# A change to a kernel

A Trainium2 kernel in raw Bass. Each change is traced through the code before it is run; then its result is given, and at the end why.

## The inputs

From the reference program:

~~~python
D_MODEL = 1024
BATCH = 1
SEQ = 512
DEPTH = 1
CHUNK = 64
Q_BLOCK = 128
ROPE_THETA = 500000.0
EPS = 1e-6
NEG = -1e30
MLA_HEADS = 8
MLA_Q_LORA = 384
MLA_KV_LORA = 256
MLA_NOPE = 64
MLA_ROPE = 32
MLA_V = 64
DSA_HEADS = 8
DSA_HEAD_DIM = 64
DSA_ROT = DSA_HEAD_DIM // 4
IDX_HEADS = 8
IDX_DIM = 64
IDX_ROT = IDX_DIM // 4
DSA_TOPK_MAX = 256
N_GROUPS = 8
EXPERTS_PER_GROUP = 4
N_EXPERTS = N_GROUPS * EXPERTS_PER_GROUP
EXPERT_FF = 256
TOPK_IN_GROUP = 2
IN_SIZES = (
    MLA_Q_LORA,
    MLA_KV_LORA,
    MLA_ROPE,
    DSA_HEADS * DSA_HEAD_DIM,
    DSA_HEADS * DSA_HEAD_DIM,
    DSA_HEADS * DSA_HEAD_DIM,
    IDX_HEADS * IDX_DIM,
    IDX_DIM,
    IDX_HEADS,
    D_MODEL,
    D_MODEL,
)
IN_WIDTH = sum(IN_SIZES)
N_META = 16
CONV_WIDTH = D_MODEL
CONV_KERNEL = 31
RWKV_HEAD = 64
RWKV_HEADS = D_MODEL // RWKV_HEAD
RWKV_WIDTH = RWKV_HEADS * RWKV_HEAD
DECAY_LORA = 64
ICLR_LORA = 64
GATE_LORA = 160
D_FF = 2816
FFN_KERNEL = 3
ALPHA = (2.0 * DEPTH) ** 0.25
def setup_inputs(seed=0):
    out = dict(first_inputs(seed))
    for name, value in second_inputs(seed + 1).items():
        if name != "x":
            out[name + "_2"] = value
    return out
def setup_inputs(seed=0):
    import zlib
    import numpy as np
    out = dict(_drawn_inputs(seed))
    spreads = {}
    factors = {'mla_q_norm_g': 2.944, 'b_router_group': 2.857, 'b_router_expert': 3.609}
    for name, (base, spread) in spreads.items():
        noise = np.random.default_rng([zlib.crc32(name.encode()), seed]).standard_normal(out[name].shape)
        drawn = base * np.exp(spread * noise) if base else spread * noise
        out[name] = __import__('jax').numpy.asarray(drawn.astype(out[name].dtype))
    for name, factor in factors.items():
        out[name] = (out[name] * factor).astype(out[name].dtype)
    return out
~~~

## The kernel

This version passes the check below. Parts that the changes do not touch are left out, as marked.

~~~python
from contextlib import ExitStack
import numpy as np
import concourse.bass as bass
from concourse import mybir
F32 = mybir.dt.float32
F32R = mybir.dt.float32r
ALU = mybir.AluOpType
ACT = mybir.ActivationFunctionType
AX = mybir.AxisListType.X
P = 128
D = 1024
KD = D // P
T1 = 512
META = 16
T2 = T1 + META
RING = 4
# ... lines 17 to 32 left out
SLAB_COUNTS = [
# ... lines 34 to 38 left out
    ("g_up", 2), ("gate_b", 8), ("rw_out", 8), ("w_o2", 8), ("ffn_up", 2 * NF), ("ffn_down", NF),
]
SLAB0, _n = {}, 0
for _name, _c in SLAB_COUNTS:
    SLAB0[_name] = _n
# ... lines 44 to 49 left out
    ("norm_mix_g", 8), ("mla_q_norm_g", 3), ("mla_kv_norm_g", 2), ("norm_ffn_g", 8), ("final_norm_g", 8),
    ("ln_in_g", 8), ("ln_in_b", 8), ("b_gate", 16), ("conv_dw", 8 * TAPS), ("conv_dw_b", 8),
    ("conv_ln_g", 8), ("conv_ln_b", 8), ("mu", 27), ("w0", 8), ("a0", 8), ("k_k", 8), ("k_a", 8),
    ("r_k", 8), ("lnx_g", 8), ("lnx_b", 8), ("ln1_g", 8), ("ln1_b", 8), ("ffn_dw", 3 * 2 * NF),
    ("ln2_g", 8), ("ln2_b", 8), ("router", 8 * 40), ("w_i", 64), ("meta", 8 * META),
]
PCOL, _n = {}, 0
for _name, _c in PARAM_COLS:
    PCOL[_name] = _n
    _n += _c
N_PARAMS = _n
CONST0 = [("ident", P), ("mean1024", P), ("ones64", P), ("mean64", P), ("eps", 4)]
# ... lines 62 to 68 stand in the diff
        out[name] = n
        n += c
    return out, n
C0, N0 = offsets(CONST0)
C1, N1 = offsets(CONST1)
C2, N2 = offsets(CONST2)
EPS_RMS, EPS_LN, EPS_GN = 0, 1, 2
def shape_constants():
    f = np.float32
    eye = np.eye(P, dtype=f)
    blk = np.kron(np.eye(2, dtype=f), np.ones((64, 64), f))
    c0 = np.zeros((P, N0), f)
    c0[:, C0["ident"]:][:, :P] = eye
    c0[:, C0["mean1024"]:][:, :P] = 1.0 / D
    c0[:, C0["ones64"]:][:, :P] = blk
    c0[:, C0["mean64"]:][:, :P] = blk / 64
    c0[:, C0["eps"]:][:, :4] = np.array([1e-6, 1e-5, 64e-5, 0], f)
    c1 = np.zeros((P, N1), f)
    c1[:, C1["mean384"]:][:, :P] = f(1.0 / QL)
    c1[:, C1["mean256"]:][:, :P] = f(1.0 / KVL)
    def rotation(starts, rot):
        half = rot // 2
        m, cos, sin = np.zeros((P, P), f), np.ones((P, T1), f), np.zeros((P, T1), f)
        inv = (f(500000.0) ** (-np.arange(half, dtype=f) * f(2.0) / f(rot))).astype(f)
        ang = (np.arange(T1, dtype=f)[:, None] * inv[None, :]).astype(f)
        for s in starts:
            for i in range(half):
                m[s + i + half, s + i] = -1.0
                m[s + i, s + i + half] = 1.0
                for r in (s + i, s + i + half):
                    cos[r], sin[r] = np.cos(ang[:, i]), np.sin(ang[:, i])
# ... lines 100 to 104 left out
        c1[:, C1["sin" + name]:][:, :T1] = sin
    c1[0:64, C1["causal"] + T1 - 64:C1["causal"] + T1] = NEG
    c1[:, C1["rev8"]:][:, :8] = np.arange(8, 0, -1)
    c1[:, C1["rev32"]:][:, :32] = np.arange(32, 0, -1)
    c1[:, C1["before"]:][:, :P] = np.arange(P)[:, None] < np.arange(P)[None, :]
    c1[:, C1["ones"]:][:, :P] = 1.0
    c1[:, C1["iota"]:][:, :P] = np.arange(P)
    c2 = np.zeros((P, N2), f)
    s, t = np.arange(P)[:, None], np.arange(P)[None, :]
    for l in range(6):
        b = 1 << l
        c2[:, C2["levels"] + l * P:][:, :P] = (s // (2 * b) == t // (2 * b)) & (s // b % 2 == 0) & (t // b % 2 == 1)
# ... lines 117 to 122 stand in the diff
    k, n = w.shape
    kt, nt = -(-k // P), -(-n // width)
    full = np.zeros((kt * P, nt, P), w.dtype)
    padded = np.zeros((kt * P, nt * width), w.dtype)
    padded[:k, :n] = w
    full[:, :, :width] = padded.reshape(kt * P, nt, width)
    b = full.reshape(kt, P, nt, P).transpose(2, 0, 1, 3).reshape(nt * kt, P, P)
    pad = -b.shape[0] % 8
    if pad:
        b = np.concatenate([b, np.zeros((pad, P, P), w.dtype)])
    return b.reshape(-1, 8, P, P).transpose(0, 2, 1, 3).reshape(-1, P, 8 * P)
def rows512(w):
    pad = -w.shape[0] % 256
    w = np.concatenate([w, np.zeros((pad, w.shape[1]), w.dtype)]) if pad else w
    return w.reshape(-1, 2, P, 512).transpose(0, 2, 1, 3).reshape(-1, P, 1024)
def lay_out(a):
    w_in, w2 = a["w_in"][0], a["w_in_2"][0]
    o = np.cumsum([0, QL, KVL, ROPE_D, 512, 512, 512, 512, HD, HEADS, D, D])
    part = [w_in[:, o[i]:o[i + 1]] for i in range(11)]
    c = 2 * D
    s = {"c_q": blocks(part[0]), "c_kv": blocks(part[1]),
         "k_r": blocks(w_in[:, o[2] - 64:o[3]], width=96),
         "q_b": blocks(part[3]), "k_b": blocks(part[4]), "v_b": rows512(part[5]),
         "q_i": blocks(part[6]), "k_i": blocks(np.concatenate([part[7], part[7]], 1)),
# ... lines 147 to 157 left out
         "wa_up": np.concatenate([a["w_decay_up_2"][0], a["a_up_2"][0]])[None],
# ... lines 159 to 192 left out
    c0, c1, c2 = shape_constants()
# ... lines 194 to 199 left out
def halves(t):
    return [(0, t)] if t <= 512 else [(0, t // 2), (t // 2, t)]
def fold(ap, t):
    return ap.rearrange("p (h w) -> p h w", h=len(halves(t)))
def program(nc, x_t, slabs, moe_slabs, params_d, router_bias, const0, const1, const2, out):
    top = ExitStack()
    with top:
        count = [0]
        def sem(name):
            count[0] += 1
            return top.enter_context(nc.semaphore(name))
        def sbt(ctx, name, shape, dt=F32):
            return ctx.enter_context(nc.sbuf_tensor(name, shape, dt))
# ... lines 213 to 216 left out
        acc = [top.enter_context(nc.psum_tensor(f"acc{j}", [P, 2, 512], F32)) for j in range(4)]
        ring = [sbt(top, f"ring{j}", [P, 1024]) for j in range(RING)]
        par = sbt(top, "par", [P, N_PARAMS])
        c0 = sbt(top, "c0", [P, N0])
        slab_in = [sem(f"slab_in{j}") for j in range(RING)]
        slab_used = sem("slab_used")
        chains = {e: [sem(f"{e}_chain"), 0] for e in ("dve", "act", "pool")}
        def link(e, eng, ins):
            c = chains[e]
            c[1] += 1
            ins.then_inc(c[0], 1)
            eng.wait_ge(c[0], c[1])
        def k0(name, n=P, at=0):
            return c0[:, C0[name] + at:C0[name] + at + n]
        def pcol(name, k, rows=P):
            return par[0:rows, PCOL[name] + k:PCOL[name] + k + 1]
        def A(j, t, rows=P, r0=0):
            n = len(halves(t))
            return acc[j][r0:r0 + rows, 0:n, 0:t // n]
# ... lines 236 to 241 left out
        def load_slabs(sp, name=None):
# ... lines 243 to 247 left out
            for n in range(issued[0], stop):
                if n - RING in split_rank:
                    sp.wait_ge(lo_made, split_rank[n - RING] + 1)
                elif n >= RING:
                    sp.wait_ge(*freed_by[n - RING])
                sp.dma_start(ring[n % RING][:, :], slabs[n]).then_inc(slab_in[n % RING], 16)
            issued[0] = stop
        def slab_wait(pe, n):
            pe.wait_ge(slab_in[n % RING], 16 * (n // RING + 1))
# ... lines 257 to 266 left out
        class Weights:
# ... lines 268 to 272 left out
            def act(self, act, n):
# ... lines 274 to 278 left out
                slab_wait(act, n)
                if n - self.depth >= self.first:
                    act.wait_ge(*freed_by[n - self.depth])
                nc.scalar.activation(self.hi[n % self.depth][:, :], ring[n % RING][:, :], ACT.Copy).then_inc(hi_made, 1)
            def pool(self, pool, n):
                pool.wait_ge(hi_made, split_rank[n] + 1)
                nc.gpsimd.tensor_tensor(self.lo[n % self.depth][:, :], ring[n % RING][:, :],
                                        self.hi[n % self.depth][:, :].bitcast(F32), ALU.subtract).then_inc(lo_made, 1)
# ... lines 287 to 305 left out
        class Operand:
# ... lines 307 to 312 left out
            def act(self, act, first=0, end=None):
                for k in range(first, end or self.kt):
                    nc.scalar.activation(self.hi[:, k, :], self.x(k), ACT.Copy).then_inc(x_hi, 1)
            def dve(self, dve):
                for k in range(self.kt):
                    dve.wait_ge(x_hi, self.base + k + 1)
                    nc.vector.tensor_tensor(self.lo[:, k, :], self.x(k), self.hi[:, k, :].bitcast(F32),
                                            ALU.subtract).then_inc(x_lo, 1)
# ... lines 321 to 334 left out
        def pe_tiles(pe, w, name, kt, nt, x, t, ready, freed, rows=P, first=0, slots=4):
            n_blocks = nt * kt
            for i in range(nt):
# ... lines 338 to 340 left out
                for k in range(kt):
                    b = i * kt + k
                    n, at = SLAB0[name] + b // 8, b % 8 * P
                    if w is None:
                        if b % 8 == 0:
                            slab_wait(pe, n)
                        pairs = [(ring[n % RING], x(k))]
                    else:
                        if b % 8 == 0:
                            hi, lo = w.wait(pe, n)
# ... lines 351 to 365 left out
        norm_sems = [sem("norm_" + n) for n in ("summed", "centred", "squared", "sq_used", "rooted", "scaled")]
        norm_base = [0] * len(norm_sems)
        def normalize(tag, src, dst, kt, t, mean, gain, bias=None, eps=EPS_RMS, func=None):
            centre = bias is not None
            summed, centred, squared, sq_used, rooted, scaled = norm_sems
            b_ = {id(s): norm_base[i] for i, s in enumerate(norm_sems)}
            for i, n in enumerate((1, kt, kt, kt, 1, kt)):
                norm_base[i] += n if centre or norm_sems[i] not in (summed, centred, scaled) else 0
            wait = lambda eng, s, n: eng.wait_ge(s, b_[id(s)] + n)
            with ExitStack() as ctx:
                sq = [sbt(ctx, f"{tag}_sq{i}", [P, t]) for i in range(4)]
                std = sbt(ctx, tag + "_std", [P, t])
                rstd = sbt(ctx, tag + "_rstd", [P, t])
                with block() as b:
                    @b.tensor
                    def _(pe):
# ... lines 382 to 387 left out
                        for k in range(kt):
                            wait(pe, squared, k + 1)
# ... lines 390 to 394 left out
                    def _(act):
                        for k in range(kt):
                            if centre:
                                wait(act, centred, k + 1)
                            if k >= 4:
                                wait(act, sq_used, k - 3)
                            nc.scalar.activation(sq[k % 4][:, :], (dst if centre else src)(k),
                                                 ACT.Square).then_inc(squared, 1)
                        wait(act, sq_used, kt)
                        nc.scalar.activation(fold(std[:, :], t), A(1, t), ACT.Sqrt,
                                             bias=k0("eps", 1, eps)).then_inc(rooted, 1)
                        if centre:
                            for k in range(kt):
                                wait(act, scaled, k + 1)
                                nc.scalar.activation(dst(k), dst(k), func or ACT.Identity, scale=gain(k),
                                                     bias=bias(k))
                    @b.vector
                    def _(dve):
                        if centre:
                            wait(dve, summed, 1)
                            for k in range(kt):
                                nc.vector.tensor_tensor(fold(dst(k), t), fold(src(k), t), A(0, t),
                                                        ALU.subtract).then_inc(centred, 1)
# ... lines 418 to 457 left out
        def attention_part(att, xt, h, k1):
# ... lines 459 to 474 left out
            with ExitStack() as px, block() as b:
# ... lines 476 to 479 left out
                def _(pe):
                    i = 0
                    for name, n in SLAB_COUNTS[:9]:
                        pe_tiles(pe, w, name, KD, n, hx, T1, tile_ready, tile_out,
                                 rows=96 if name == "k_r" else P, first=i)
                        i += n
                    pe.wait_ge(tile_out, i)
                    for k in range(KD):
                        n = SLAB0["v_b"] + k // 2
                        if k % 2 == 0:
                            hi, lo = w.wait(pe, n)
# ... lines 491 to 504 left out
                def _(act):
                    w.begin(act, ["c_q"], hx)
                    def take(i):
                        name, d, f = dests[i]
                        act.wait_ge(tile_ready, i + 1)
                        rows = 96 if name == "k_r" else P
# ... lines 511 to 534 left out
            with block() as b:
# ... lines 536 to 550 left out
                def _(act):
                    for i in range(16):
                        act.wait_ge(up_ready, i + 1)
                        d, rows = (qa, 96) if i < 8 else (ka, 64)
# ... lines 555 to 565 left out
            with ExitStack() as rx, block() as b:
                prod = [sbt(rx, f"rope_prod{i}", [P, T1]) for i in range(2)]
                @b.tensor
                def _(pe):
                    for i, (x, kind) in enumerate(rope_tiles):
                        rows = 96 if kind else P
# ... lines 572 to 577 left out
                def _(dve):
                    for i, (x, kind) in enumerate(rope_tiles):
                        rows = 96 if kind else P
# ... lines 581 to 589 left out
                def _(pool):
                    for i, (x, kind) in enumerate(rope_tiles):
                        rows = 96 if kind else P
# ... lines 593 to 601 left out
            with ExitStack() as ix, block() as b:
# ... lines 603 to 623 left out
                def _(dve):
                    for u, (qt, hd) in enumerate(units):
# ... lines 626 to 630 left out
                        else:
                            dve.wait_ge(rel_used, u)
                            ins = nc.vector.scalar_tensor_tensor(out=s[:, :], in0=rel[u % 4][:, 0:nk], scalar=w,
# ... lines 634 to 711 left out
        def attend(tag, q, key, v, bias, scale, o):
            s_ready, s_out, probs, scaled, pt_ready, pt_out, o_ready, o_out = attend_sems
# ... lines 714 to 810 left out
        def route(h, k1, h_hi, h_lo, comb, rank, passes):
            logits_ready, biased, hot_made, ranked = sem("rt_logits"), sem("rt_biased"), sem("rt_hot"), sem("rt_ranked")
            shifted, exped, paired, exped2 = sem("rt_shifted"), sem("rt_exped"), sem("rt_paired"), sem("rt_exped2")
            turned, rounded, parted = sem("rt_turned"), sem("rt_rounded"), sem("rt_parted")
            with ExitStack() as rx, block() as b:
# ... lines 816 to 847 left out
                            nc.tensor.matmul(acc[0][:, 0, 8 * tok:8 * tok + 8], k1("before" if t == tok else "ones"),
                                             hot[:, t, :], start=(t == 0), stop=(t == tok))
# ... lines 850 to 853 left out
                def _(dve):
# ... lines 855 to 867 left out
                    def first_best(x, top, n, rev, tmp, best, signal=None):
# ... lines 869 to 872 left out
                        ins = v.tensor_tensor(best, tmp, bc(9, n), ALU.is_equal)
# ... lines 874 to 922 left out
        def experts(mx, xt, h, k1):
# ... lines 924 to 936 left out
            scattered, added, moved_on = sem("scattered"), sem("moe_added"), sem("moved_on")
            bank = lambda i: acc[i // 2][:, i % 2, :]
            SCAT = [2, 3, 7]
            with ExitStack() as ex, block() as b:
# ... lines 941 to 981 left out
                def _(pe):
# ... lines 983 to 997 left out
                            mm = nc.tensor.transpose(bank(7)[:, t * P:(t + 1) * P], gm[:, t, :].bitcast(F32), k0("ident"))
                        mm.then_inc(onehot_t, 1)
                    def body(n, g):
# ... lines 1001 to 1003 left out
                        def gate_up(e):
                            if e >= 2:
                                pe.wait_ge(hid_made, n * 4 + e - 1)
                            for i in range(4):
                                hi, lo = slab(number["gate_up", e, i])
# ... lines 1009 to 1021 left out
                                mm = nc.tensor.transpose(bank(4)[:, f * P:(f + 1) * P], hid[e % 2][:, f * P:(f + 1) * P], k0("ident"))
                            mm.then_inc(hid_turned, 1)
                        def down(e):
# ... lines 1025 to 1027 left out
                            for f in range(2):
                                hi, lo = slab(number["down", e, f])
# ... lines 1030 to 1113 left out
                def _(dve):
                    tt = nc.vector.tensor_tensor
# ... lines 1116 to 1119 left out
                    def slots(n):
                        for i in range(2):
                            dve.wait_ge(g_hi, n * 2 + i + 1)
                            at = slice(512 * i, 512 * i + 512)
                            tt(hg[1][:, at], bank(5 + i), hg[0][:, at].bitcast(F32), ALU.subtract).then_inc(g_lo, 1)
                    def body(n, g):
# ... lines 1126 to 1137 left out
                        def turn(e):
                            dve.wait_ge(hid_hi, n * 4 + e + 1)
                            tt(hidt[e % 2][1][:, :], bank(4)[:, 0:FF], hidt[e % 2][0][:, :].bitcast(F32),
                               ALU.subtract).then_inc(hid_lo, 1)
# ... lines 1142 to 1158 left out
                        for i in range(2):
                            dve.wait_ge(y_hi, n * 2 + i + 1)
                            at = slice(512 * i, 512 * i + 512)
                            tt(ys[1][:, at], bank(2 + i), ys[0][:, at].bitcast(F32), ALU.subtract).then_inc(y_lo, 1)
                        slots(n + 1)
                        for k in range(KD):
                            dve.wait_ge(scattered, n * KD + k + 1)
                            tt(xt[:, k, :], xt[:, k, :], bank(SCAT[k % 3]), ALU.add).then_inc(added, 1)
                        rests(22, 24)
                    def next_pass(ps):
# ... lines 1169 to 1171 left out
                        nc.vector.tensor_scalar(rank[:, :, :], rank[:, :, :], -float(P), None, ALU.add).then_inc(moved_on, 1)
# ... lines 1173 to 1178 left out
        def second_block(h):
            with ExitStack() as sx:
                c2 = sbt(sx, "c2", [P, N2])
                def k2(name, n=P, at=0):
                    return c2[:, C2[name] + at:C2[name] + at + n]
                ht = lambda k: h[:, k, :]
                const2_in, meta_in = sem("const2_in"), sem("meta_in")
                with block() as b:
                    @b.sync
                    def _(sp):
                        sp.dma_start(c2[:, :], const2).then_inc(const2_in, 16)
# ... lines 1190 to 1199 left out
        def mixers(rx, h, k2):
            spilled = sem("spilled")
            wa, xg = sbt(rx, "wa", [P, T2]), sbt(rx, "xg", [P, 2, T2])
            r, k, v = (sbt(rx, n, [P, KD, T2]) for n in ("rw_r", "rw_k", "rw_v"))
            with ExitStack() as cx:
# ... lines 1205 to 1210 left out
                with ExitStack() as gx, block() as b:
# ... lines 1212 to 1229 left out
                    def _(dve):
                        hx.dve(dve)
                        nc.vector.memset(cp[:, :, 0:TAPS - 1], 0.0)
                        for i in range(8):
                            dve.wait_ge(glu_sig, i + 1)
                            nc.vector.tensor_tensor(fold(cp[:, i, TAPS - 1:], T2), fold(sg[i % 2][:, :], T2),
                                                    A(2 * i % 4, T2), ALU.mult).then_inc(glu_out, 2)
# ... lines 1237 to 1248 left out
                N_MIX = len(rw_dest)
                SLOTS = 2
                csum = lambda q: A(2 + q % 2, T2)
                with ExitStack() as tx, block() as b:
# ... lines 1253 to 1262 left out
                    def _(act):
                        act.wait_ge(zeroed, 4)
                        def take(i):
                            act.wait_ge(rw_ready, i + 1)
                            if i >= N_MIX:
                                act.wait_ge(conv_done, i - N_MIX + 1)
                                act.wait_ge(rw_out, i)
                                nc.scalar.activation(fold(y1(i - N_MIX), T2), A(i % SLOTS, T2), ACT.Sigmoid,
                                                     bias=pcol("b_gate", i - N_MIX)).then_inc(rw_out, 1)
# ... lines 1272 to 1278 left out
                    def _(pool):
                        nc.gpsimd.tensor_scalar(keep[:, :], par[:, o_mu:o_mu + 27], -1.0, 1.0, ALU.mult,
                                                ALU.add).then_inc(zeroed, 1)
# ... lines 1282 to 1285 left out
                    def _(dve):
# ... lines 1287 to 1289 left out
                        def conv(n):
# ... lines 1291 to 1296 left out
                            else:
                                d = fold(cv[:, q, :], T2) if j == TAPS - 1 else csum(q)
                                ins = nc.vector.scalar_tensor_tensor(out=d, in0=x, scalar=tap(q, j), in1=csum(q),
# ... lines 1300 to 1304 left out
                        def mix(i):
                            dve.wait_ge(rw_shifted, i + 1)
                            nc.vector.scalar_tensor_tensor(out=fold(rw_dest[i], T2), in0=A(i % SLOTS, T2), scalar=keep[:, i:i + 1],
                                                           in1=fold(sh[i % 3][:, 0:T2], T2), op0=ALU.mult, op1=ALU.add).then_inc(rw_out, 1)
# ... lines 1309 to 1321 left out
                normalize("lnconv", lambda q: cv[:, q, :], lambda q: cv[:, q, :], KD, T2, k0("mean1024"),
                          lambda q: pcol("conv_ln_g", q), lambda q: pcol("conv_ln_b", q), EPS_LN, ACT.Silu)
                ya_out, ya_done = sem("ya_out"), sem("ya_done")
                with ExitStack() as px, block() as b:
# ... lines 1326 to 1336 left out
                    def _(dve):
                        vx.dve(dve)
                        for i in range(8):
                            dve.wait_ge(ya_out, i + 1)
                            nc.vector.tensor_tensor(fold(y1(i), T2), fold(y1(i), T2), A(i % 4, T2),
# ... lines 1342 to 1344 left out
                        w.all_pool(pool, ["conv_out"])
                    @b.sync
                    def _(sp):
                        load_slabs(sp, "conv_out")
                        sp.dma_start(h_d, h[:, :, :]).then_inc(spilled, 16)
                        sp.wait_ge(ya_done, 8)
                        sp.dma_start(y_d, cp[:, :, 0:T2]).then_inc(spilled, 16)
                        sp.wait_ge(spilled, 32)
            with ExitStack() as wx:
                lw, a = sbt(wx, "rw_lw", [P, KD, T2]), sbt(wx, "rw_a", [P, KD, T2])
                xt = sbt(wx, "scratch", [P, KD, T1])
                kk = h
# ... lines 1357 to 1363 stand in the diff
            with block() as b:
                @b.scalar
                def _(act):
                    nc.scalar.activation(wa[0:64, :], wa[0:64, :], ACT.Tanh).then_inc(tanhed, 1)
                    for i in range(16):
                        act.wait_ge(up_ready, i + 1)
                        d, name = (lw, "w0") if i % 2 == 0 else (a, "a0")
                        nc.scalar.activation(fold(d[:, i // 2, :], T2), A(i % 4, T2), ACT.Sigmoid,
                                             bias=pcol(name, i // 2)).then_inc(up_read, 1)
                @b.tensor
                def _(pe):
                    pe.wait_ge(tanhed, 1)
                    n = SLAB0["wa_up"]
                    slab_wait(pe, n)
                    for i in range(16):
# ... lines 1379 to 1381 left out
                        for s, (lo, hi) in enumerate(halves(T2)):
                            mm = nc.tensor.matmul(acc[i % 4][:, s, 0:hi - lo], ring[n % RING][r0:r0 + 64, i // 2 * P:i // 2 * P + P],
                                                  wa[r0:r0 + 64, lo:hi], start=True, stop=True)
# ... lines 1385 to 1392 left out
            with ExitStack() as nx, block() as b:
                sq = [xt[:, 2 * i:2 * i + 2, :].rearrange("p a t -> p (a t)")[:, 0:T2] for i in range(4)]
                root = [sbt(nx, f"kk_root{i}", [P, T2]) for i in range(2)]
                scr = sbt(nx, "key_scr", [P, T2])
                omk = sbt(nx, "omk", [P, KD])
                @b.vector
                def _(dve):
# ... lines 1400 to 1403 left out
                    for i in range(8):
# ... lines 1405 to 1410 left out
                        nc.vector.tensor_tensor(kk[:, i, :], kk[:, i, :], root[i % 2][:, :], ALU.mult).then_inc(normed, 1)
                def root_of(act, i):
# ... lines 1413 to 1415 left out
                    nc.scalar.activation(fold(root[i % 2][:, :], T2), A(i % 4, T2), ACT.Sqrt).then_inc(kk_root, 1)
                @b.scalar
                def _(act):
                    for i in range(8):
# ... lines 1420 to 1422 left out
                        nc.scalar.activation(sq[i % 4], kk[:, i, :], ACT.Square).then_inc(kk_sq, 1)
# ... lines 1424 to 1433 left out
                            mm = nc.tensor.matmul(acc[i % 4][:, s, 0:hi - lo], k0("ones64"), sq[i % 4][:, lo:hi],
                                                  start=True, stop=True)
# ... lines 1436 to 1438 left out
            with ExitStack() as nx, block() as b:
# ... lines 1440 to 1443 left out
                def _(dve):
                    def scan(i):
                        link("dve", dve, nc.vector.tensor_scalar(lw[:, i, :], lw[:, i, :], -float(np.exp(-0.5)), None, ALU.mult))
                        nc.vector.tensor_tensor_scan(lw[:, i, :], k2("resets", T2), lw[:, i, :], 0.0, ALU.mult,
                                                     ALU.add).then_inc(scanned, 1)
# ... lines 1449 to 1464 left out
                def _(act):
                    for i in range(8):
# ... lines 1467 to 1470 left out
                        nc.scalar.activation(eu[i % 2][:, :], lw[:, i, :], ACT.Exp).then_inc(e_up, 1)
                        nc.scalar.activation(ed[i % 2][:, :], lw[:, i, :], ACT.Exp, scale=-1.0).then_inc(e_dn, 1)
# ... lines 1473 to 1482 left out
        def recurrence(xt, wa, r, k, v, kk, a, o, wc, k2):
# ... lines 1484 to 1531 left out
            with ExitStack() as nx, block() as b:
# ... lines 1533 to 1548 left out
                def _(pe):
                    mmul = nc.tensor.matmul
                    chunk0 = 0
                    for ti, (t0, n, chunks, nl) in enumerate(tiles):
# ... lines 1553 to 1560 left out
                        for bp in range(2):
                            def gram(m, p):
                                rows = slice(64 * p, 64 * p + 64)
# ... lines 1564 to 1626 left out
                        for j, (c0_, cn) in enumerate(chunks):
# ... lines 1628 to 1630 left out
                            for q in range(8):
                                for p in range(2):
                                    rows = slice(64 * p, 64 * p + 64)
# ... lines 1634 to 1638 left out
                            heads = lambda q: [(p, 64 * (2 * q + p), bank(2)[64 * p:64 * p + 64, q * 64:q * 64 + 64]) for p in range(2)]
# ... lines 1640 to 1645 left out
                        for half in range(2):
                            for q in range(4 * half, 4 * half + 4):
# ... lines 1648 to 1654 left out
                                for j, (c0_, cn) in enumerate(chunks):
                                    for p in range(2):
                                        rows = slice(64 * p, 64 * p + 64)
# ... lines 1658 to 1662 left out
                def _(act):
                    cp_ = lambda d, s_: nc.scalar.activation(d, s_, ACT.Copy)
                    for ti, (t0, n, chunks, nl) in enumerate(tiles):
# ... lines 1666 to 1668 left out
                        for bp in range(2):
# ... lines 1670 to 1677 left out
                            for p in range(2):
                                after(act, ti, "pe", "ug", bp, p)
                                rows = slice(64 * p, 64 * p + 64)
# ... lines 1681 to 1687 left out
                def _(dve):
                    tt = nc.vector.tensor_tensor
                    link("dve", dve, nc.vector.memset(S[0][:, :, :], 0.0))
                    chunk0 = 0
                    for ti, (t0, n, chunks, nl) in enumerate(tiles):
# ... lines 1693 to 1722 left out
                        for j, (c0_, cn) in enumerate(chunks):
                            after(dve, ti, "pe", "u", j)
                            cr = slice(c0_, c0_ + cn)
                            for p in range(2):
                                ins = tt(uv[cr, :, p, :], uv[cr, :, p, :], bank(p)[cr, :].rearrange("p (q t) -> p q t", q=8), ALU.add)
# ... lines 1728 to 1731 left out
                            link("dve", dve, tt(sn[:, :, :], s[:, :, :], bank(2).rearrange("p (q t) -> p q t", q=8), ALU.add))
                            did(tt(sn[:, :, :], sn[:, :, :], wc[:, :, cg:cg + 1].to_broadcast([P, 8, 64]), ALU.mult),
# ... lines 1734 to 1737 left out
                def _(pool):
                    tt = nc.gpsimd.tensor_tensor
                    for ti, (t0, n, chunks, nl) in enumerate(tiles):
                        for bp in range(2):
                            def off_diagonal(l, p):
                                did(tt(OT[l % 2][p][0:n, :, 0:n], at[p][0:n, :, 0:n], mask(k2("levels", P, l * P), n), ALU.mult),
                                    ti, "pool", "ot", bp, l, p)
                            for p in range(2):
                                after(pool, ti, "dve", "gram", bp, p, 0)
                                if bp or ti:
                                    after(pool, *((ti, "pe", "ug", 0, p) if bp else (ti - 1, "pe", "ug", 1, p)))
                                off_diagonal(1, p)
                            for p in range(2):
                                d = MT[p][0:n, :, 0:n]
                                link("pool", pool, tt(d, at[p][0:n, :, 0:n], mask(k2("levels"), n), ALU.mult))
                                did(tt(d, d, mask(k0("ident"), n), ALU.add), ti, "pool", "mt", bp, p)
                            for l in range(2, nl):
                                for p in range(2):
                                    if l > 2:
# ... lines 1757 to 1800 stand in the diff
                def _(act):
                    nc.scalar.activation(xg[:, :, :], xg[:, :, :], ACT.Sigmoid).then_inc(sig, 1)
                    for i in range(8):
                        act.wait_ge(centred, i + 1)
# ... lines 1805 to 1844 stand in the diff
                    load_slabs(sp, "g_up")
        def merge(h, y, gb, o):
            back = sem("unspilled")
            g_ready, g_out, o_ready, o_out, y_done = (sem("mg_" + n) for n in ("g_ready", "g_out", "o_ready", "o_out", "y_done"))
            with ExitStack() as px, block() as b:
                hx = Operand(px, "mg", KD, T2)
                w = Weights(px, "mg")
                hx.start(lambda q: h[:, q, :])
                @b.sync
                def _(sp):
                    sp.dma_start(h[:, :, :], h_d).then_inc(back, 16)
                    sp.wait_ge(back, 16)
# ... lines 1857 to 1863 left out
                def _(act):
                    act.wait_ge(back, 16)
                    w.begin(act, ["gate_b"], hx)
                    def take(i):
                        act.wait_ge(g_ready, i + 1)
                        nc.scalar.activation(fold(gb[:, i, :], T2), A(i % 4, T2), ACT.Sigmoid,
                                             bias=pcol("b_gate", 8 + i)).then_inc(g_out, 1)
# ... lines 1871 to 1877 left out
            with ExitStack() as px, block() as b:
# ... lines 1879 to 1896 left out
                def _(pool):
# ... lines 1898 to 1900 left out
                    for i in range(8):
# ... lines 1902 to 1904 left out
                        nc.gpsimd.tensor_tensor(y[:, i, :], y[:, i, :], gb[:, i, :], ALU.add).then_inc(y_done, 1)
# ... lines 1906 to 1910 left out
            with ExitStack() as px, block() as b:
# ... lines 1912 to 1922 left out
                def _(dve):
                    yx.dve(dve)
                    for i in range(8):
                        dve.wait_ge(w_ready, i + 1)
                        nc.vector.scalar_tensor_tensor(out=fold(h[:, i, :], T2), in0=fold(h[:, i, :], T2), scalar=ALPHA,
                                                       in1=A(i % 4, T2), op0=ALU.mult, op1=ALU.add).then_inc(w_out, 1)
# ... lines 1929 to 1936 left out
        def ffn(h):
            up_ready, up_read, tapped, silued, hid_made = (sem("ff_" + n) for n in ("up_ready", "up_read", "tapped", "silued", "hid"))
            dn_ready, dn_out, stored = sem("ff_dn_ready"), sem("ff_dn_out"), sem("out_stored")
            with ExitStack() as fx:
                hid = sbt(fx, "ff_hid", [P, NF, T2])
                with ExitStack() as ux, block() as b:
# ... lines 1943 to 1956 left out
                    def _(act):
                        w.begin(act, ["ffn_up"], hx)
                        act.wait_ge(padded, 4)
                        def take(i):
# ... lines 1961 to 1963 left out
                            nc.scalar.activation(fold(up[i % 4][:, 2:2 + T2], T2), A(i % 4, T2), ACT.Copy).then_inc(up_read, 1)
# ... lines 1965 to 1969 left out
                    def _(dve):
# ... lines 1971 to 1974 left out
                        for i in range(2 * NF):
# ... lines 1976 to 1984 left out
                            nc.vector.scalar_tensor_tensor(out=d, in0=up[i % 4][:, 2:2 + T2], scalar=tap(2), in1=d,
                                                           op0=ALU.mult, op1=ALU.add).then_inc(tapped, 1)
# ... lines 1987 to 2001 left out
                with ExitStack() as dx, block() as b:
# ... lines 2003 to 2019 left out
                    def _(dve):
                        ux.dve(dve)
                        for i in range(8):
                            dve.wait_ge(dn_ready, i + 1)
                            nc.vector.scalar_tensor_tensor(out=fold(h[:, i, :], T2), in0=fold(h[:, i, :], T2), scalar=ALPHA,
                                                           in1=A(i % 4, T2), op0=ALU.mult, op1=ALU.add).then_inc(dn_out, 1)
# ... lines 2026 to 2038 left out
        with ExitStack() as second:
            with ExitStack() as first:
                xt = first.enter_context(nc.sbuf_tensor("xt", [P, KD, T1], F32, side="right"))
# ... lines 2042 to 2054 left out
    got = _run(nc, [arrays], core_ids=[0]).results[0]["out_t"]
    return _np.ascontiguousarray(_np.asarray(got).transpose(2, 1, 0).reshape(1, T1, D))
~~~

## The check

Each version is built for the chip and then run in the instruction-level simulator with its race detector on. The run must end, and the outputs must be finite and agree with the reference within bounds. A version can fail by a data race, a semaphore race, a deadlock, NaN or inf, wrong values, a read of memory that it has not written, or a refusal by the build. The simulator fills memory that was never written with NaN and refuses most reads of bytes that still belong to an earlier tile.

## Change 1, to the kernel above

~~~diff
--- before.py
+++ after.py
@@ -62,7 +62,7 @@
 CONST1 = [("mean384", P), ("mean256", P), ("rot64", P), ("rot96", P), ("cos64", T1), ("sin64", T1),
           ("cos96", T1), ("sin96", T1), ("causal", T1), ("rev8", 8), ("rev32", 32),
           ("before", P), ("ones", P), ("iota", P)]
-CONST2 = [("levels", 6 * P), ("level0_low", P), ("strict", P), ("incl", P), ("resets", T2)]
+CONST2 = [("levels", 6 * P), ("level0_low", P), ("strict", P), ("incl", P), ("resets", T2), ("heads", P)]
 def offsets(table):
     out, n = {}, 0
     for name, c in table:
@@ -117,6 +117,7 @@
     c2[:, C2["level0_low"]:][:, :P] = c2[:, C2["levels"]:][:, :P].T
     c2[:, C2["strict"]:][:, :P] = (s // CH == t // CH) & (s < t)
     c2[:, C2["incl"]:][:, :P] = (s // CH == t // CH) & (s <= t)
+    c2[:, C2["heads"]:][:, :P] = (np.arange(P)[None, :] % 16 == 2 * (np.arange(P)[None, :] // 16) + np.arange(P)[:, None] // 64) / f(64)
     c2[:, C2["resets"]:][:, :T2] = np.arange(T2)[None, :] % CH != 0
     return c0, c1, c2
 def blocks(w, width=P, rows=None):
@@ -1357,7 +1358,7 @@
                 wc = sbt(wx, "rw_wc", [P, KD, 9])
                 decay_and_keys(xt, wa, r, k, v, kk, a, lw, wc, k2)
                 recurrence(xt, wa, r, k, v, kk, a, lw, wc, k2)
-                group_norm_and_gate(xt, r, k, v, lw, xg)
+                group_norm_and_gate(xt, r, k, v, lw, xg, k2)
                 merge(h, r, k, lw)
         def decay_and_keys(xt, wa, r, k, v, kk, a, lw, wc, k2):
             tanhed, up_ready, up_read = sem("tanhed"), sem("wu_ready"), sem("wu_read")
@@ -1757,44 +1758,51 @@
                                         after(pool, ti, "pe", "x", bp, l - 2, p)
                                     off_diagonal(l, p)
                     pool.wait_ge(pool_did, base["pool"])
-        def group_norm_and_gate(xt, r, k, v, o, xg):
+        def group_norm_and_gate(xt, r, k, v, o, xg, k2):
             meaned, centred, squared, varred, rooted = (sem("gn_" + n) for n in ("meaned", "centred", "squared", "varred", "rooted"))
-            scaled, shifted, prod_made, bonus, bonus_read = (sem("gn_" + n) for n in ("scaled", "shifted", "prod", "bonus", "bonus_read"))
+            inverted, spread, scaled, shifted = (sem("gn_" + n) for n in ("inverted", "spread", "scaled", "shifted"))
+            prod_made, bonus, bonus_read = (sem("gn_" + n) for n in ("prod", "bonus", "bonus_read"))
             added, g_ready, gated, sig = (sem("gn_" + n) for n in ("added", "g_ready", "gated", "sig"))
             with ExitStack() as nx, block() as b:
                 view = lambda i: xt[:, 2 * i:2 * i + 2, :].rearrange("p a t -> p (a t)")[:, 0:T2]
                 sq, prod = [view(0), view(1)], [view(2), view(3)]
-                root = [sbt(nx, f"gn_root{i}", [P, T2]) for i in range(2)]
-                bon = [sbt(nx, f"gn_bon{i}", [P, T2]) for i in range(2)]
+                root = sbt(nx, "gn_root", [16, T2])
+                of_heads = lambda i: k2("heads", 16, 16 * i)
+                to_channels = lambda i: k0("ident")[0:16, 2 * i:2 * i + 2].unsqueeze(2).to_broadcast([16, 2, 64])
                 @b.tensor
                 def _(pe):
-                    def over(j, mat, x):
+                    def over(j, mat, x, rows=P, start=True, stop=True):
                         for s, (lo, hi) in enumerate(halves(T2)):
-                            mm = nc.tensor.matmul(acc[j][:, s, 0:hi - lo], mat, x[:, lo:hi], start=True, stop=True)
+                            mm = nc.tensor.matmul(acc[j][0:rows, s, 0:hi - lo], mat, x[:, lo:hi], start=start, stop=stop)
                         return mm
-                    n = SLAB0["g_up"]
-                    for i in range(8):
-                        if i >= 1:
-                            pe.wait_ge(centred, i)
-                        over(0, k0("mean64"), o[:, i, :]).then_inc(meaned, 1)
+                    def variance(i):
+                        pe.wait_ge(squared, i + 1)
+                        over(2, of_heads(i), sq[i % 2], 16, i == 0, i == 7).then_inc(varred, 1)
+                    for i in range(8):
+                        if i >= 2:
+                            pe.wait_ge(centred, i - 1)
+                        over(i % 2, k0("mean64"), o[:, i, :]).then_inc(meaned, 1)
                         pe.wait_ge(prod_made, i + 1)
                         if i >= 1:
                             pe.wait_ge(bonus_read, i)
-                        over(2, k0("ones64"), prod[i % 2]).then_inc(bonus, 1)
-                        pe.wait_ge(squared, i + 1)
+                        over(3, k0("ones64"), prod[i % 2]).then_inc(bonus, 1)
                         if i >= 1:
-                            pe.wait_ge(rooted, i)
-                        over(1, k0("mean64"), sq[i % 2]).then_inc(varred, 1)
-                        if i == 0:
-                            pe.wait_ge(sig, 1)
-                            slab_wait(pe, n)
-                            slab_wait(pe, n + 1)
-                        else:
-                            pe.wait_ge(gated, i)
+                            variance(i - 1)
+                    variance(7)
+                    n = SLAB0["g_up"]
+                    pe.wait_ge(sig, 1)
+                    slab_wait(pe, n)
+                    slab_wait(pe, n + 1)
+                    pe.wait_ge(centred, 8)
+                    pe.wait_ge(bonus_read, 8)
+                    pe.wait_ge(inverted, 1)
+                    for i in range(8):
+                        if i >= 2:
+                            pe.wait_ge(scaled, i - 1)
+                            pe.wait_ge(gated, i - 1)
+                        over(2 * i % 4, to_channels(i), root).then_inc(spread, 1)
                         for q in range(2):
-                            for s, (lo, hi) in enumerate(halves(T2)):
-                                mm = nc.tensor.matmul(acc[3][:, s, 0:hi - lo], ring[(n + q) % RING][:, i * P:(i + 1) * P],
-                                                      xg[:, q, lo:hi], start=(q == 0), stop=(q == 1))
+                            mm = over((2 * i + 1) % 4, ring[(n + q) % RING][:, i * P:(i + 1) * P], xg[:, q, :], P, q == 0, q == 1)
                         mm.then_inc(g_ready, 1)
                     freed_by[n] = freed_by[n + 1] = (g_ready, 8)
                 @b.scalar
@@ -1805,40 +1813,47 @@
                         if i >= 2:
                             act.wait_ge(varred, i - 1)
                         nc.scalar.activation(sq[i % 2], o[:, i, :], ACT.Square).then_inc(squared, 1)
-                        act.wait_ge(varred, i + 1)
-                        if i >= 2:
-                            act.wait_ge(scaled, i - 1)
-                        nc.scalar.activation(fold(root[i % 2][:, :], T2), A(1, T2), ACT.Sqrt,
-                                             bias=k0("eps", 1, EPS_GN)).then_inc(rooted, 1)
+                    act.wait_ge(varred, 8)
+                    nc.scalar.activation(fold(root[:, :], T2), A(2, T2, 16), ACT.Sqrt,
+                                         bias=k0("eps", 1, EPS_GN)[0:16, :]).then_inc(rooted, 1)
+                    for i in range(8):
                         act.wait_ge(scaled, i + 1)
                         nc.scalar.activation(o[:, i, :], o[:, i, :], ACT.Identity, scale=pcol("lnx_g", i),
                                              bias=pcol("lnx_b", i)).then_inc(shifted, 1)
                 @b.vector
                 def _(dve):
                     tt = nc.vector.tensor_tensor
-                    for i in range(8):
-                        dve.wait_ge(meaned, i + 1)
-                        tt(fold(o[:, i, :], T2), fold(o[:, i, :], T2), A(0, T2), ALU.subtract).then_inc(centred, 1)
-                        if i >= 2:
-                            dve.wait_ge(bonus, i - 1)
+                    def product(i):
                         nc.vector.scalar_tensor_tensor(out=prod[i % 2], in0=r[:, i, :], scalar=pcol("r_k", i), in1=k[:, i, :],
                                                        op0=ALU.mult, op1=ALU.mult).then_inc(prod_made, 1)
-                        dve.wait_ge(bonus, i + 1)
-                        if i >= 2:
-                            dve.wait_ge(added, i - 1)
-                        tt(fold(bon[i % 2][:, :], T2), fold(v[:, i, :], T2), A(2, T2), ALU.mult).then_inc(bonus_read, 1)
-                        dve.wait_ge(rooted, i + 1)
-                        link("dve", dve, nc.vector.reciprocal(root[i % 2][:, :], root[i % 2][:, :]))
-                        tt(o[:, i, :], o[:, i, :], root[i % 2][:, :], ALU.mult).then_inc(scaled, 1)
+                    def gate(i):
                         dve.wait_ge(added, i + 1)
                         dve.wait_ge(g_ready, i + 1)
-                        tt(fold(o[:, i, :], T2), fold(o[:, i, :], T2), A(3, T2), ALU.mult).then_inc(gated, 1)
+                        tt(fold(o[:, i, :], T2), fold(o[:, i, :], T2), A((2 * i + 1) % 4, T2), ALU.mult).then_inc(gated, 1)
+                    product(0)
+                    for i in range(8):
+                        dve.wait_ge(meaned, i + 1)
+                        tt(fold(o[:, i, :], T2), fold(o[:, i, :], T2), A(i % 2, T2), ALU.subtract).then_inc(centred, 1)
+                        if i + 1 < 8:
+                            if i >= 1:
+                                dve.wait_ge(bonus, i)
+                            product(i + 1)
+                        dve.wait_ge(bonus, i + 1)
+                        tt(fold(v[:, i, :], T2), fold(v[:, i, :], T2), A(3, T2), ALU.mult).then_inc(bonus_read, 1)
+                    dve.wait_ge(rooted, 1)
+                    nc.vector.reciprocal(root[:, :], root[:, :]).then_inc(inverted, 1)
+                    for i in range(8):
+                        dve.wait_ge(spread, i + 1)
+                        tt(fold(o[:, i, :], T2), fold(o[:, i, :], T2), A(2 * i % 4, T2), ALU.mult).then_inc(scaled, 1)
+                        if i >= 2:
+                            gate(i - 2)
+                    gate(6)
+                    gate(7)
                 @b.gpsimd
                 def _(pool):
                     for i in range(8):
                         pool.wait_ge(shifted, i + 1)
-                        pool.wait_ge(bonus_read, i + 1)
-                        nc.gpsimd.tensor_tensor(o[:, i, :], o[:, i, :], bon[i % 2][:, :], ALU.add).then_inc(added, 1)
+                        nc.gpsimd.tensor_tensor(o[:, i, :], o[:, i, :], v[:, i, :], ALU.add).then_inc(added, 1)
                     pool.wait_ge(added, 8)
                 @b.sync
                 def _(sp):
~~~

### Trace

1. Hunks in order.
 - `CONST2` gains `("heads", P)`: 128 more fp32 columns in `c2`, so `N2` grows by 512 bytes per partition.
 - `shape_constants` fills `c2[:, C2["heads"]:]`.
 - The call and the signature of `group_norm_and_gate` gain `k2`.
 - Semaphores: `inverted` and `spread` are new; the others keep their names.
 - Buffers: two `gn_root` [128, 528] and two `gn_bon` become one `root` [16, 528]; `v` now receives the bonus product in place.
 - TensorE: one loop becomes two. acc0/acc1 take the means, acc3 the bonus and acc2 the accumulated variance; then all four take spread and gate outputs.
 - ScalarE: one `Sqrt` over 16 rows replaces eight.
 - VectorE: phase one centres and makes products; one reciprocal follows; phase two scales and gates, with gates delayed two trips.
 - GpSimd: reads `v[:, i, :]` in place of `bon`, and its `bonus_read` wait goes.

2. The `heads` values. Column j of row p is 1/64 where `j % 16 == 2*(j//16) + p//64`. For i=3, `of_heads(3)` is columns 48..63; rows 0..63 hit local column 6 and rows 64..127 column 7. The output is [16, 264] per half, and tile i adds its two heads to rows 2i and 2i+1 and zeros to the others. After eight tiles every row holds one head's variance. The values are right.

3. Accumulation in acc2. `over(2, of_heads(i), sq[i % 2], 16, i == 0, i == 7)` starts at i=0 for each half, and the halves lie in separate banks (`[P, 2, 512]` fp32, 2 KiB each). The Trainium skill says a first matmul clears the bits of its whole bank in the written quadrants. Between i=0 and i=7 the other matmuls go to acc0, acc1 and acc3, so nothing clears the open group. Closed.

4. Spread operand. `k0("ident")[0:16, 2 * i:2 * i + 2].unsqueeze(2).to_broadcast([16, 2, 64])` reads partitions 0..15, with free steps inside the partition and a zero step last. Channel 64a+b gets `root` row 2i+a, which is the right head. `root` is [16, 528], also at partition 0, so K=16 matches. Whether the builder takes a three-dimensional stationary pattern is not settled by the printed lines; no printed rule forbids it. `k2` is passed and `c2` is filled by `second_block`.

5. Phase one, first trips. VectorE: `product(0)` gives `prod_made`=1. TensorE i=0: acc0 written, `meaned`=1; `prod_made`≥1 holds; acc3 written, `bonus`=1. VectorE i=0: centres (`centred`=1), `product(1)` (`prod_made`=2), waits `bonus`≥1, multiplies v0, `bonus_read`=1.
 TensorE i=1: acc1, `meaned`=2; waits `prod_made`≥2 and `bonus_read`≥1; acc3, `bonus`=2; `variance(0)` waits `squared`≥1, which ScalarE gives after `centred`≥1. VectorE i=1: centres o1, waits `bonus`≥1, `product(2)` overwrites prod[0], already read by the first bonus matmul.
 Does this close into a cycle? TensorE i=2 needs `centred`≥1 (met), `prod_made`≥3 (VectorE i=1, needing only `meaned` 2 and `bonus` 1) and `bonus_read`≥2 (end of VectorE i=1, after `bonus` 2). All are reachable.

6. Phase one, middle and last. ScalarE at i=5 waits `centred`≥6 and `varred`≥4 before writing sq[1]. `varred` 4 is `variance(3)`, issued at TensorE i=4. At i=7 it needs `varred`≥6, from `variance(5)` in TensorE i=6. `variance(7)` after the loop needs `squared` 8, which needs `centred` 8, which needs `meaned` 8 from TensorE i=7. Phase one ends with `varred`=8.

7. Between phases. ScalarE waits `varred`≥8 and writes `root` from acc2 (`rooted`=1); VectorE waits it and inverts in place, `inverted`=1. TensorE waits `centred`≥8 (acc0, acc1 free), `bonus_read`≥8 (acc3 free) and `inverted`≥1 (acc2 read by the `Sqrt` earlier). Bank reuse and the reading of `root` are ordered.

8. The removed `bonus_read` wait of GpSimd. Could it read v before the product lands? GpSimd waits `shifted`, which follows `scaled`, which follows `spread`, and TensorE waited `bonus_read`≥8 before any spread. Ordered. `merge(h, r, k, lw)` does not take v, so its loss is harmless.

9. Phase two by hand. TensorE:
 `if i >= 2:` `pe.wait_ge(scaled, i - 1)` and `pe.wait_ge(gated, i - 1)`, then `over(2 * i % 4, ...).then_inc(spread, 1)`.
 VectorE, in each trip: `dve.wait_ge(spread, i + 1)`, the multiply with `scaled`, then `if i >= 2: gate(i - 2)`.
 - TensorE i=0: banks acc0 and acc1; `spread`=1, `g_ready`=1.
 - TensorE i=1: acc2 and acc3; `spread`=2, `g_ready`=2.
 - VectorE i=0: `scaled`=1, no gate. VectorE i=1: `scaled`=2, no gate.
 - TensorE i=2: `scaled`≥1 holds; `gated`≥1 is required, and `gated`=0.
 - VectorE i=2: requires `spread`≥3, and `spread`=2.
 Where does the first `gated` come from? Only from `gate(0)`, which stands behind the `spread`≥3 wait in trip i=2. Where does the third `spread` come from? Only from TensorE trip i=2, behind `gated`≥1.

10. Can anything else break the cycle? `gated` is the fresh semaphore `gn_gated`, incremented only in `gate`. `spread` is incremented only in the TensorE loop. ScalarE reaches `shifted`=2 and GpSimd `added`=2, then both wait; `gate(0)` could run on its own inputs (`added` 1, `g_ready` 1), but VectorE is held in program order at the earlier wait. The tail calls `gate(6)` and `gate(7)` come later still. The cycle is independent of timing.

11. Remaining places. Per partition the function drops two 2112-byte `bon` tiles and one `root`, while `c2` adds 512 bytes; that total cannot be formed from the printed lines, and the growth is small. Each new VectorE multiply has one PSUM input. The eps bias `[0:16, :]` matches the 16 rows.

12. Weighing. The arithmetic, bank reuse and ordering in phase one close. The certain fault is in phase two: TensorE trip 2 needs `gated` 1, VectorE needs `spread` 3 before it can give it. It is met on every schedule, once the build accepts the operands. The only thing that might come first is a refusal of the broadcast stationary operand or of space, neither shown. The forecast is that the kernel hangs in `group_norm_and_gate`.

Verdict before the run: it deadlocks (chance of passing: 3 in 100).

### Result

The version was refused by the build.

~~~text
AssertionError: matmul: the stationary operand (lhsT) lowers to [[516, 16], [1, 2], [0, 64]], which must be a [K, M] pattern with exactly one free dimension (got 3 dims including the partition dim); slice or rearrange lhsT so its free dims merge (the compiler back end: "RHS AP can only have one free dimension")
  line 1361, in mixers: group_norm_and_gate(xt, r, k, v, lw, xg, k2)
  line 1772, in group_norm_and_gate: @b.tensor
  line 1803, in _: over(2 * i % 4, to_channels(i), root).then_inc(spread, 1)
  line 1776, in over: mm = nc.tensor.matmul(acc[j][0:rows, s, 0:hi - lo], mat, x[:, lo:hi], start=start, stop=stop)
~~~

## Trying a fix

The build refuses `over(2 * i % 4, to_channels(i), root)`. The change's `to_channels` line takes `ident` of `c0`, row length 4*128 + 4 = 516, as 16 partitions, 2 columns, each repeated 64 times with step 0: `[[516, 16], [1, 2], [0, 64]]`. Steps 1 and 0 cannot merge here, and this stationary operand may have one free dimension. A repair must supply real, contiguous 128-column selectors; expanding the identity once into SBUF keeps the single-root design and adds no constant. The refusal also hid the cycle of step 9: TensorE trip 2 needs `gated` 1, while VectorE waits for `spread` 3 before `gate(0)`. Putting `gate(i - 2)` before that wait frees the banks first.

~~~diff
--- before.py
+++ after.py
@@ -1768,6 +1768,7 @@
                 sq, prod = [view(0), view(1)], [view(2), view(3)]
                 root = sbt(nx, "gn_root", [16, T2])
+                channels = sbt(nx, "gn_channels", [16, KD * P])
                 of_heads = lambda i: k2("heads", 16, 16 * i)
-                to_channels = lambda i: k0("ident")[0:16, 2 * i:2 * i + 2].unsqueeze(2).to_broadcast([16, 2, 64])
+                to_channels = lambda i: channels[:, i * P:(i + 1) * P]
                 @b.tensor
                 def _(pe):
@@ -1831,4 +1832,6 @@
                         dve.wait_ge(g_ready, i + 1)
                         tt(fold(o[:, i, :], T2), fold(o[:, i, :], T2), A((2 * i + 1) % 4, T2), ALU.mult).then_inc(gated, 1)
+                    link("dve", dve, nc.vector.tensor_copy(channels[:, :].rearrange("p (h c) -> p h c", c=64),
+                                                           k0("ident")[0:16, 0:16].unsqueeze(2).to_broadcast([16, 16, 64])))
                     product(0)
                     for i in range(8):
@@ -1844,8 +1847,8 @@
                     nc.vector.reciprocal(root[:, :], root[:, :]).then_inc(inverted, 1)
                     for i in range(8):
+                        if i >= 2:
+                            gate(i - 2)
                         dve.wait_ge(spread, i + 1)
                         tt(fold(o[:, i, :], T2), fold(o[:, i, :], T2), A(2 * i % 4, T2), ALU.mult).then_inc(scaled, 1)
-                        if i >= 2:
-                            gate(i - 2)
                     gate(6)
                     gate(7)
~~~

Each selector becomes a [16, 128] slice with one free dimension; the linked copy precedes `inverted`, which TensorE awaits. `gate(0)` needs only `added` 1 and `g_ready` 1, so `gated` 1 precedes `spread` 3. The new tile takes 4096 bytes per partition, less than the 6336 dropped, even with 512 for `heads`. Left-out later allocations and semaphore totals remain a small risk, as does the broadcast copy; passing is likely. Chance of passing: 83 in 100.

The patched version passed the check.

The pass confirms that the expanded selectors build and that the reordered loop ends; neither repair was run alone, so the hang is traced, not run, and the patched version was not run on a chip. For the check the patch cures the refusal, and the single root and the gates two trips behind stay. "must supply real, contiguous" is too strict: the message asks for "exactly one free dimension". No other printed line needs mending.

## Why change 1 failed

Without `perf_mode=DoubleRow`, a matmul's stationary operand must lower to a partition dimension and one free dimension; the build's own message states it, during emission. Before the change these lines were protected because the function's stationary operands were plain slices, such as `k0("mean64")`, and each root was already spread over the channels. For the second fault: a wait must not precede, in its own engine's order, the increment that its producer needs. The old VectorE loop gated each tile within its own trip.

On a chip. The build refuses this version, so no program exists and nothing reaches a chip.

The trace in hindsight. Step 4 stopped at the right place and let it go: it wrote that "no printed rule forbids it", so it left the question open on the absence of a rule. Lowering the pattern by hand would have shown two free dimensions that cannot merge. The legible stationary operands, such as `k0("mean64")` and `ring[(n + q) % RING][:, i * P:(i + 1) * P]`, are plain two-dimensional slices. Step 12 named this refusal as something that might come first, but ranked it below the hang.

Steps 9 and 10 stand on the code, though that hang was never run. The patched version does not have it: VectorE reaches `gate(0)` before it waits for the third spread.

To carry over. When a change hands a matmul without `perf_mode=DoubleRow` a broadcast or multi-axis view as its stationary operand, write out its [step, count] pairs and check that the free dimensions merge into one; a zero step after a nonzero one, as in `[1, 2], [0, 64]`, does not. A refusal at emission comes before any hang the same loop contains.
